# A change to a kernel

A Trainium2 kernel in raw Bass. Each change is traced through the code before it is run; then its result is given, and at the end why.

## The inputs

From the reference program:

~~~python
D_MODEL = 1024
BATCH = 1
SEQ = 256
DEPTH = 2
HEAD_DIM = 64
SWA_HEADS = 6
SWA_KV_HEADS = 2
SWA_WINDOW = 128
SWA_BLOCK = 128
SSD_HEADS = 6
SSD_HEAD_DIM = 64
SSD_D_INNER = SSD_HEADS * SSD_HEAD_DIM
SSD_GROUPS = 2
SSD_STATE = 64
SSD_CONV = 5
SSD_CHUNK = 128
DIFF_HEADS = 4
DIFF_QK_DIM = 32
DIFF_V_DIM = 2 * DIFF_QK_DIM
DIFF_Q_BLOCK = 128
N_ALIBI_HEADS = SWA_HEADS + DIFF_HEADS
A_Q_DIM = SWA_HEADS * HEAD_DIM
A_KV_DIM = SWA_KV_HEADS * HEAD_DIM
SSD_BC_DIM = SSD_GROUPS * SSD_STATE
SSD_CONV_DIM = SSD_D_INNER + 2 * SSD_BC_DIM
SSD_DT_DIM = 2 * SSD_HEADS
DIFF_QK_WIDTH = DIFF_HEADS * 2 * DIFF_QK_DIM
DIFF_V_WIDTH = DIFF_HEADS * DIFF_V_DIM
D_IN = A_Q_DIM + 2 * A_KV_DIM + SSD_D_INNER + SSD_CONV_DIM + SSD_DT_DIM + 2 * DIFF_QK_WIDTH + DIFF_V_WIDTH
D_MIX = A_Q_DIM + SSD_D_INNER + DIFF_V_WIDTH
N_EXPERT_GROUPS = 4
EXPERTS_PER_GROUP = 8
N_EXPERTS = N_EXPERT_GROUPS * EXPERTS_PER_GROUP
EXPERT_TOP_K = 2
D_FF_EXPERT = 512
NORM_EPS = 1e-6
~~~

The reference program's inputs, by name, type and shape:

~~~text
x: float32 [1, 256, 1024]
attn_norm_w: float32 [2, 1024]
w_in: float32 [2, 1024, 2444]
swa_sink: float32 [2, 6]
ssd_conv_w: float32 [2, 5, 640]
ssd_conv_b: float32 [2, 640]
ssd_dt_bias: float32 [2, 2, 6]
ssd_a_log: float32 [2, 2, 6]
ssd_d: float32 [2, 6]
ssd_norm_w: float32 [2, 384]
diff_lambda: float32 [2, 4, 32]
diff_subln_w: float32 [2, 64]
w_out: float32 [2, 1024, 1024]
ffn_norm_w: float32 [2, 1024]
w_router_group: float32 [2, 1024, 4]
b_router_group: float32 [2, 4]
w_router_expert: float32 [2, 1024, 32]
b_router_expert: float32 [2, 32]
w_gate: float32 [2, 32, 1024, 512]
w_up: float32 [2, 32, 1024, 512]
w_down: float32 [2, 32, 512, 1024]
final_norm_w: float32 [1024]
~~~

## The kernel

This version passes the check below. Parts that the changes do not touch are left out, as marked.

~~~python
import math
from contextlib import ExitStack
import concourse.bass as bass
from concourse import mybir
ALU = mybir.AluOpType
ACT = mybir.ActivationFunctionType
AX_X = mybir.AxisListType.X
F32 = mybir.dt.float32
BF16 = mybir.dt.bfloat16
I32 = mybir.dt.int32
P = 128
DEPTH, SEQ, D = 2, 256, 1024
TT = SEQ // P
KC = D // P
EPS = 1e-6
NEG = -1e30
A_H, A_KV, A_D = 6, 2, 64
REP = A_H // A_KV
WINDOW = 128
S_H, S_P, S_N, S_G, TAPS = 6, 64, 64, 2, 5
S_IN = S_H * S_P
S_REP = S_H // S_G
C_H, C_QK, C_V = 4, 32, 64
A_Q, A_K = A_H * A_D, A_KV * A_D
S_CONV = S_IN + 2 * S_G * S_N
CC = S_CONV // P
O_AQ = 0
O_AK = O_AQ + A_Q
O_AV = O_AK + A_K
O_Z = O_AV + A_K
O_XBC = O_Z + S_IN
O_DT = O_XBC + S_CONV
O_CQ = O_DT + 2 * S_H
O_CK = O_CQ + 2 * C_H * C_QK
O_CV = O_CK + 2 * C_H * C_QK
D_IN = O_CV + C_H * C_V
D_MIX = A_Q + S_IN + C_H * C_V
MC = D_MIX // P
SLOPE = [2.0 ** (-8.0 * (i + 1) / (A_H + C_H)) for i in range(A_H + C_H)]
A_SCALE, C_SCALE = A_D ** -0.5, C_QK ** -0.5
W_IN_PIECES = [[(O_XBC, 512)], [(O_XBC + 512, O_CQ - O_XBC - 512), (O_CV, D_IN - O_CV)], [(O_AQ, O_AV)], [(O_AV, O_XBC - O_AV)],
               [(O_CQ, O_CV - O_CQ)]]
IN_WIDTH = [sum(w for _, w in piece) for piece in W_IN_PIECES]
DC = 2 * S_H + C_H * C_V
W_OUT_PIECES = [(0, 512), (512, 512)]
OUT_ROWS = MC // 2
PIECES = len(W_IN_PIECES) + len(W_OUT_PIECES)
PW = 512
NG, EPG = 4, 8
NE = NG * EPG
FF = 512
FC = FF // P
SLOTS = 32
NQ = P // SLOTS
GQ, DQ = FF // NQ, D // NQ
MORE = SEQ // SLOTS - 1
HALF = KC // 2
SUM_ORDER = (0, 2, 3, 1)
CHUNK = KC * PW
RING, LATE, REACH = 8, 3, 7
EDGES = (0, NE - 1)
WEIGHTS = ([("in", n) for n in range(len(W_IN_PIECES))] + [("out", n) for n in range(len(W_OUT_PIECES))]
           + [(part, e) for e in range(NE) for part in (("front", "back", "down") if e in EDGES else ("gate", "up", "down"))])
PLACE = {c: n for n, c in enumerate(WEIGHTS)}
ALL = [(li, part, n) for li in range(DEPTH) for part, n in WEIGHTS]
K_AN, K_FN, K_CW, K_CB = 0, KC, 2 * KC, 2 * KC + CC * TAPS
NCOL = K_CB + CC
ROWS = 3 * 32 + 2 * S_H
R_SN = 0
R_SL = R_SN + S_IN
ROW0 = R_SL + C_V
R_D = 0
R_DTB = R_D + S_H
R_AL = R_DTB + 2 * S_H
R_SK = R_AL + 2 * S_H
R_LP = R_SK + A_H
R_LI = R_LP + 4 * C_QK
R_RB = R_LI + 2
NROW = R_RB + NG + NE
NROUTER = KC + 4
ORDER = """
# ... lines 82 to 90 left out
STEPS = [(name, *map(int, index)) for name, *index in (step.split(".") for step in ORDER.split())]
ON_PE = {"xT", "rs", "xbc", "dc", "cq", "aq", "ak", "cum", "xs", "cB", "cumT", "rows", "aS", "cS", "y", "v", "z", "pT", "ck", "oa", "od",
         "sS", "yn", "oS", "cn", "outA", "outB", "fT", "lg", "seed", "cnt", "rank", "ov"}
ON_DVE = {"xc2", "wt", "cnt", "sq", "xbc", "cq", "aq", "ak", "ck", "par", "lam", "dt", "dta", "conv", "silu", "cum", "cb", "row", "sc", "nm",
          "z", "zs", "y", "sS", "yn", "oS", "cn", "sd", "rs2", "lg", "route", "rank", "ov"}
ON_ACT = {"sq", "rs", "par", "lam", "dta", "cumT", "silu", "seg", "sc", "v", "zs", "yq", "pT", "dc", "oa", "od",
          "xT", "xs", "cb", "sa", "xn2", "route"}
def shared(step):
    return step[0] == "fT"
def on(engine, step):
    if engine == "pe":
        return step[0] in ON_PE
    if shared(step):
        return (step[1] % 2 == 0) == (engine == "act")
    if engine == "dve" and step == ("oS", 0):
        return False
    return step[0] in (ON_DVE if engine == "dve" else ON_ACT)
COUNT = {e: {} for e in ("pe", "act", "dve")}
# ... lines 109 to 112 left out
def piece_of(step):
    kind = step[0]
    if kind in ("outA", "outB"):
        return len(W_IN_PIECES) + (kind == "outB")
    return {"xbc": int(step[-1] == 4), "dc": 1, "aq": 2, "ak": 2, "v": 3, "z": 3, "cq": 4, "ck": 4}.get(kind)
USERS = [[step for step in COUNT["pe"] if piece_of(step) == n] for n in range(PIECES)]
FREED_BY = [steps[-1] for steps in USERS]
HT_USERS = [step for step in COUNT["pe"] if piece_of(step) in range(len(W_IN_PIECES))]
LATE_FREED_BY = [("y", S_H // 2 - 1), ("outB", NQ - 1), ("lg",)]
def freed_when(li, part, n):
    if part in ("in", "out"):
        return (li, 0, PE_PLACE[FREED_BY[n if part == "in" else len(W_IN_PIECES) + n]])
    return (li, 1 + n, {"front": 0, "down": 2}.get(part, 1))
# ... lines 126 to 128 left out
    for li, part, n in ALL:
# ... lines 130 to 142 left out
PE_PLACE = {step: i for i, step in enumerate(COUNT["pe"])}
SLOT_OF, HELD_BY = place_chunks()
TRANSFERS = {c: len(W_IN_PIECES[c[2]]) if c[1] == "in" else 2 if c[1] in ("front", "back") else 1 for c in ALL}
USES = {c: TRANSFERS[c] + sum(TRANSFERS[b] for b in ALL[:i] if SLOT_OF[b] == SLOT_OF[c]) for i, c in enumerate(ALL)}
def reader(step):
    if shared(step):
        return "act" if step[1] % 2 == 0 else "dve"
    return "dve" if step[0] in ("xbc", "cq", "aq", "ak", "ck", "cum", "cb", "z", "sc", "y", "sS", "yn", "oS", "cn", "lg", "cnt", "rank", "ov") else "act"
PE_STEPS = list(COUNT["pe"])
FIRST_OUT = PE_STEPS.index(("outA", 0))
AT = {step: i for i, step in enumerate(STEPS)}
HEAD = [i % A_KV * REP + i // A_KV for i in range(A_H)]
def tenants(step):
    if step[0] == "aS":
        return [("sc", A_KV * step[1] + i) for i in range(A_KV)]
    if step[0] == "cS":
        return [("sc", A_H + 4 * step[1] + i) for i in range(4)]
    if step[0] == "cB":
        return [("cb", g) for g in range(S_G)]
    if step[0] == "rows":
        return [("seg", 2 * step[1] + a, d) for a in range(2) for d in range(2)]
    if step[0] == "oS":
        return [("oS", 1)] * (1 - step[1])
    return [step]
def read_at(tenant):
    at = AT[tenant]
    if tenant[0] == "pT" and tenant[1] >= 2:
        h = tenant[1]
        at = max(at, AT["oa", min(h // 2 - 1, 2)] if h < A_H + 2 else AT["od", 0])
    return at
BANK, HELD = {}, {}
# ... lines 174 to 188 left out
def build_encoder(nc, x_in, cols, rows, w_in, w_out, w_router, w_gate, w_up, w_down, final_w, out):
    with ExitStack() as ctx:
        def sem(name):
            return ctx.enter_context(nc.semaphore(name))
        base = [-(-nc.sbuf_base // 64) * 64]
        def sb(name, shape, dt=F32, at=None):
            size = math.prod(shape[1:]) * (2 if dt == BF16 else 4)
            here = at[0] if at is not None else base[0]
            t = nc.alloc_sbuf_tensor_at(name, shape, dt, offset=here)
            (at if at is not None else base)[0] = here + -(-size // 64) * 64
            return t
# ... lines 200 to 209 left out
        before = sb("before", [P, P])
# ... lines 211 to 215 left out
        distw = sb("distw", [P, TT * P + P])
        iota = sb("iota", [P, SEQ + SLOTS])
        tie = sb("tie", [P, NE])
        prior = sb("prior", [1, 2])
# ... lines 220 to 231 left out
        E = [[sb(f"E{i}{d}", [P, 3, P], at=q) for d in range(2)] for i in range(2)]
# ... lines 233 to 245 left out
        PAD = SEQ + TAPS - 1
# ... lines 247 to 294 left out
        q = [choice]
        Pw = [sb(f"Pw{i}", [P, TT, P], at=q) for i in range(2)]
        m2[0] = max(m2[0], q[0])
        R = sb("R", [P, TT, NE], at=m2)
        W = sb("W", [P, TT, NE], at=m2)
        cnt = sb("cnt", [NE, 2 + MORE], at=m2)
        Pb = [sb(f"Pb{i}", [P, TT, SLOTS], at=m2) for i in range(2)]
        PwT = [sb(f"PwT{i}", [P, TT, P], at=scratch) for i in range(2)]
        PwTx = sb("PwTx", [P, TT, P], at=scratch)
        xg = [sb(f"xg{i}", [P, KC, SLOTS], at=scratch) for i in range(2)]
        ysb = sb("ysb", [P, DQ], at=scratch)
        ysbx = sb("ysbx", [P, DQ], at=scratch)
        th = sb("th", [P, GQ], at=scratch)
        actT = sb("actT", [P, P], at=scratch)
        assert scratch[0] <= x_end
# ... lines 310 to 313 left out
        ps = [ctx.enter_context(nc.psum_tensor(f"ps{i}", [P, 512], F32)) for i in range(8)]
        b_prep, b_gate, b_places, b_y = ps[4], ps[5], ps[6], ps[7]
        done = {e: sem(f"{e}_step_done") for e in ("pe", "act", "dve")}
        consts_ready, x_loaded, params_ready, router_ready = sem("consts_ready"), sem("x_loaded"), sem("params_ready"), sem("router_ready")
        more_cleared, ident_ready = sem("more_cleared"), sem("ident_ready")
        head_landed = sem("head_landed")
        landed = [sem(f"landed{i}") for i in range(RING + LATE)]
        names = ("prep_ready", "gather_mm", "xg_ready", "places_mm", "places_copied", "front_mm", "hidden_mm", "tanh_ready", "actT_ready",
                 "down_mm", "y_copied", "combined")
        M = {n: sem(n) for n in names}
        V = {n: sem("extra_" + n) for n in names}
# ... lines 325 to 327 left out
        NCONST = 17
        def nth(li, who, *steps):
            return li * len(COUNT[who]) + max(COUNT[who][step] for step in steps)
        def chunk(li, part, n):
            slot = SLOT_OF[li, part, n]
            return slot, landed[slot], 16 * USES[li, part, n]
        def gate_half(li, e):
            return 0 if e in EDGES else int(chunk(li, "gate", e)[0] > chunk(li, "up", e)[0]) * GQ
        def passes_before(eng, e):
            return eng.value_load(more[0:1, NE + e:NE + e + 1], min_val=0, max_val=DEPTH * 2 * SEQ // SLOTS)
        def extra_passes(eng, e):
            return eng.value_load(more[0:1, e:e + 1], min_val=0, max_val=MORE)
        left_at = {}
        block = ctx.enter_context(nc.Block())
        @block.sync
        def _(sp_):
            x_v = x_in.rearrange("o (t p) d -> p (o t) d", p=P)
            sp_.dma_start(x[:, :, :], x_v).then_inc(x_loaded, 16)
            def load(li, part, n):
                slot, signal, _ = chunk(li, part, n)
                to = ring[:, slot, :]
                if part == "in":
                    to = to[:, 0:KC * IN_WIDTH[n]].rearrange("p (k n) -> p k n", k=KC)
                    for c0, w in W_IN_PIECES[n][1:]:
                        sp_.dma_start(to[:, :, IN_WIDTH[n] - w:], w_in[li, :, c0:c0 + w].rearrange("(k p) n -> p k n", p=P)
                                      ).then_inc(signal, 16)
                    c0, w = W_IN_PIECES[n][0]
                    to, src = to[:, :, 0:w], w_in[li, :, c0:c0 + w].rearrange("(k p) n -> p k n", p=P)
                    if n == 0:
                        sp_.dma_start(to[:, 0:HALF, :], src[:, 0:HALF, :]).then_inc(head_landed, 16)
                        to, src = to[:, HALF:, :], src[:, HALF:, :]
                elif part == "out":
                    to = to.rearrange("p (c n) -> p c n", c=OUT_ROWS)
                    src = w_out[li, n * OUT_ROWS * P:(n + 1) * OUT_ROWS * P, :].rearrange("(c p) n -> p c n", p=P)
                elif part == "down":
                    src = w_down[li, n, :, :].rearrange("(p c) d -> p (c d)", c=FC)
                    if n == NE - 1:
                        half = FC // 2 * D
                        sp_.dma_start(to[:, 0:half], src[:, 0:half]).then_inc(last_down_half, 16)
                        to, src = to[:, half:], src[:, half:]
                elif part in ("gate", "up"):
                    src = (w_gate if part == "gate" else w_up)[li, n, :, :].rearrange("(p k) f -> p (k f)", k=KC)
                else:
                    k0 = HALF * FF * (part == "back")
                    for h, w in enumerate((w_gate, w_up)):
                        src = w[li, n, :, :].rearrange("(p k) f -> p (k f)", k=KC)[:, k0:k0 + HALF * FF]
                        sp_.dma_start(to[:, h * HALF * FF:(h + 1) * HALF * FF], src).then_inc(signal, 16)
                    return
                sp_.dma_start(to, src).then_inc(signal, 16)
            def wait_freed(li, holder):
                if holder[0] == "late":
# ... lines 379 to 391 left out
                else:
                    sp_.wait_ge(M["down_mm" if part == "down" else "hidden_mm"], li * NE + n + 1)
            def load_params(li):
                sp_.dma_start(colp[:, :], cols[li, :, :]).then_inc(params_ready, 16)
                sp_.dma_start(rowp[:, :], rows[li, ROW0:ROW0 + NROW].partition_broadcast(P)).then_inc(params_ready, 16)
            def load_router(li):
                sp_.dma_start(wr[:, :, :], w_router[li, :, :].rearrange("(k p) n -> p k n", p=P)).then_inc(router_ready, 16)
                for b in range(KC):
                    sp_.dma_start(fnk[b::KC, :], cols[li, :, K_FN + b:K_FN + b + 1].rearrange("(k a) o -> a (k o)", k=KC),
                                  allow_slow_non_contiguous=True
                                  ).then_inc(router_ready, 16)
                sp_.dma_start(snw[:, :], rows[li, R_SN:R_SN + S_IN].rearrange("(c p) -> p c", p=P), allow_slow_non_contiguous=True
                              ).then_inc(router_ready, 16)
                for half in range(2):
                    sp_.dma_start(slw[half * C_V:(half + 1) * C_V, :], rows[li, R_SL:R_SL + C_V].rearrange("(p o) -> p o", o=1),
                                  allow_slow_non_contiguous=True).then_inc(router_ready, 16)
            for li in range(DEPTH):
                for i, (part, n) in enumerate(WEIGHTS):
                    if HELD_BY[li, part, n] is not None:
                        wait_freed(li, HELD_BY[li, part, n])
                    if li == 0 and i == 0:
# ... lines 413 to 429 left out
        def _(pool):
            g = nc.gpsimd
            n = [0]
            def put(ins):
                n[0] += 1
                ins.then_inc(consts_ready, 1)
            def sync():
                pool.wait_ge(consts_ready, n[0])
            g.memset(more[:, :], 0).then_inc(more_cleared, 1)
            g.memset(ident[:, :], 0.0).then_inc(ident_ready, 1)
            pool.wait_ge(ident_ready, 1)
            g.affine_select(out=ident[:, :], in_=ident[:, :], compare_op=ALU.not_equal, fill=1.0, base=0,
                            pattern=[[-1, P]], channel_multiplier=1).then_inc(ident_ready, 1)
            for t in (upto, since, before, ones):
                put(g.memset(t[:, :], 1.0))
            put(g.memset(prior[:, :], 0.0))
            put(g.iota(dist[:, :], pattern=[[-1, TT * P + P]], base=P, channel_multiplier=1,
                       allow_small_or_imprecise_dtypes=True))
            put(g.iota(iota[:, :], pattern=[[1, SEQ + SLOTS]], base=0, channel_multiplier=0,
                       allow_small_or_imprecise_dtypes=True))
            put(g.iota(tie[:, :], pattern=[[-1, NE]], base=64, channel_multiplier=0,
                       allow_small_or_imprecise_dtypes=True))
            sync()
            row = [[1, P]]
            back = [[-1, P]]
            put(g.affine_select(out=upto[:, :], in_=upto[:, :], compare_op=ALU.is_ge, fill=0.0, base=0,
                                pattern=row, channel_multiplier=-1))
            put(g.affine_select(out=since[:, :], in_=since[:, :], compare_op=ALU.is_ge, fill=0.0, base=0,
                                pattern=back, channel_multiplier=1))
            put(g.affine_select(out=before[:, :], in_=before[:, :], compare_op=ALU.is_ge, fill=0.0, base=-1,
                                pattern=row, channel_multiplier=-1))
            put(g.tensor_scalar(distw[:, :], dist[:, :], -1.0, None, ALU.mult))
            sync()
            wide, ediw = [[-1, TT * P + P]], [[1, TT * P + P]]
            put(g.affine_select(out=distw[:, :], in_=distw[:, :], compare_op=ALU.is_ge, fill=0.0, base=P,
                                pattern=wide, channel_multiplier=1))
            put(g.affine_select(out=dist[:, :], in_=dist[:, :], compare_op=ALU.is_ge, fill=0.0, base=-P,
                                pattern=ediw, channel_multiplier=-1))
            sync()
            put(g.tensor_tensor(dist[:, :], dist[:, :], distw[:, :], ALU.add))
            sync()
            put(g.affine_select(out=distw[:, :], in_=dist[:, :], compare_op=ALU.is_ge, fill=NEG, base=P + WINDOW,
                                pattern=wide, channel_multiplier=1))
            sync()
            put(g.affine_select(out=distw[:, :], in_=distw[:, :], compare_op=ALU.is_ge, fill=NEG, base=WINDOW - P,
                                pattern=ediw, channel_multiplier=-1))
            assert n[0] == NCONST
        @block.tensor
        def _(pe):
            mm, tr = nc.tensor.matmul, nc.tensor.transpose
            pe.wait_ge(ident_ready, 2)
            def gather(S, picks):
                for t in range(TT):
                    for j in range(NQ):
                        last = mm(b_prep[j * SLOTS:(j + 1) * SLOTS, 0:DQ], picks[:, t, :], xh[:, t, j * DQ:(j + 1) * DQ],
                                  start=(t == 0), stop=(t == TT - 1))
                last.then_inc(S["gather_mm"], 1)
            def places(S, weighted):
                for t in range(TT):
                    last = tr(b_places[:, t * P:(t + 1) * P], weighted[:, t, :], ident[:, :])
                last.then_inc(S["places_mm"], 1)
            def hidden(S, tokens, li, e):
                if e in EDGES:
                    for half, part in enumerate(("front", "back")):
                        slot, signal, count = chunk(li, part, e)
                        both = ring[:, slot, :].rearrange("p (h n) -> p h n", h=2)
                        pe.wait_ge(signal, count)
                        for k in range(HALF):
                            for j in range(NQ):
                                o = k * FF + j * GQ
                                last = mm(b_gate[j * SLOTS:(j + 1) * SLOTS, 0:2 * GQ], tokens[:, half * HALF + k, :],
                                          both[:, :, o:o + GQ], start=(half + k == 0), stop=(half == 1 and k == HALF - 1))
                        last.then_inc(S["hidden_mm" if half else "front_mm"], 1)
                    return
                (a, a_signal, a_count), (b, b_signal, b_count) = chunk(li, "gate", e), chunk(li, "up", e)
                low, high = min(a, b), max(a, b)
                pe.wait_ge(a_signal, a_count)
                pe.wait_ge(b_signal, b_count)
                for k in range(KC):
                    for j in range(NQ):
                        o = k * FF + j * GQ
                        last = mm(b_gate[j * SLOTS:(j + 1) * SLOTS, 0:2 * GQ], tokens[:, k, :],
                                  ring[:, low:high + 1:high - low, o:o + GQ], start=(k == 0), stop=(k == KC - 1))
                last.then_inc(S["hidden_mm"], 1)
            def down(S, li, e):
                slot, signal, count = chunk(li, "down", e)
                if e == NE - 1:
                    pe.wait_ge(last_down_half, 16 * (li + 1))
                else:
                    pe.wait_ge(signal, count)
                for c in range(FC):
                    if e == NE - 1 and c == FC // 2:
                        pe.wait_ge(signal, count)
                    for j in range(NQ):
                        o = c * D + j * DQ
                        last = mm(b_y[j * SLOTS:(j + 1) * SLOTS, 0:DQ], actT[:, c * SLOTS:(c + 1) * SLOTS],
                                  ring[:, slot, o:o + DQ], start=(c == 0), stop=(c == FC - 1))
                last.then_inc(S["down_mm"], 1)
            def combine(S, places_, y):
                for t in range(TT):
                    for j in range(NQ):
                        r = slice(j * SLOTS, (j + 1) * SLOTS)
                        last = mm(ps[j][:, t * DQ:(t + 1) * DQ], places_[r, t, :], y[r, :],
                                  start=False, stop=False, skip_group_check=True)
                last.then_inc(S["combined"], 1)
            for li in range(DEPTH):
                def piece(n, step=None):
                    part = ("in", n) if n < len(W_IN_PIECES) else ("out", n - len(W_IN_PIECES))
                    slot, signal, count = chunk(li, *part)
                    if n == 0 and step == HT_USERS[0]:
                        pe.wait_ge(head_landed, 16 * (li + 1))
                    elif step is None or step == USERS[n][0]:
                        pe.wait_ge(signal, count)
                    if part[0] == "out":
                        return ring[:, slot, :].rearrange("p (c n) -> p c n", c=OUT_ROWS)
                    return ring[:, slot, 0:KC * IN_WIDTH[n]].rearrange("p (k n) -> p k n", k=KC)
# ... lines 546 to 549 left out
                for s in steps:
# ... lines 551 to 570 left out
                    elif kind in ("xbc", "cq", "aq", "ak", "ck"):
                        w = piece(piece_of(s), s)
                        c = s[1] if len(s) > 1 else 0
                        for k in range(KC):
                            if s == HT_USERS[0]:
                                pe.wait_ge(done["act"], nth(li, "act", ("xT", k // 2)))
                                if k == HALF:
                                    _, rest_landed, count = chunk(li, "in", 0)
                                    pe.wait_ge(rest_landed, count)
                            if kind == "xbc":
                                lhs = w[:, k, (c % 4) * P:(c % 4 + 1) * P]
# ... lines 582 to 701 left out
                    elif kind == "oa":
# ... lines 703 to 705 left out
                        for g in range(A_KV):
                            half = HEAD[A_KV * c + g] % 2
                            for kc in range(TT):
                                last = mm(bank[half * A_D:(half + 1) * A_D, 0:SEQ], vt[:, kc, g * A_D:(g + 1) * A_D],
                                          ptb[g][:, kc, :], start=(kc == 0), stop=(kc == TT - 1))
                    elif kind == "od":
# ... lines 712 to 752 left out
                                          start=False, stop=False, skip_group_check=True)
                    elif kind == "cnt":
                        pe.wait_ge(done["dve"], nth(li, "dve", ("lg",)))
                        for t in range(TT):
                            last = mm(bank[0:NE, 0:1], sel[:, t, :], ones[:, 0:1], start=(t == 0), stop=(t == 1))
                    elif kind == "rank":
                        mm(bank[:, 0:NE], before[:, :], sel[:, 0, :], start=True, stop=True)
                        mm(bank[:, NE:2 * NE], ones[:, :], sel[:, 0, :], start=True, stop=False)
                        last = mm(bank[:, NE:2 * NE], before[:, :], sel[:, 1, :], start=False, stop=True)
                    elif kind == "ov":
                        pe.wait_ge(done["dve"], nth(li, "dve", ("cnt",)))
                        mm(bank[0:1, 0:NE], cnt[:, 1:2], ident[0:NE, 0:NE], start=True, stop=True)
                        last = mm(bank[0:1, NE:2 * NE + 1], cnt[:, 1:2], before[0:NE, 0:NE + 1], start=True, stop=True)
                    if li > 0 and s == HT_USERS[0]:
                        continue
                    last.then_inc(done["pe"], 2 if li > 0 and s == ("rs",) else 1)
                first = li * NE
                pe.wait_ge(done["act"], nth(li, "act", ("xn2",)))
                pe.wait_ge(M["prep_ready"], 2 * first + 1)
                gather(M, Pb[0])
                pe.wait_ge(done["dve"], nth(li, "dve", ("ov",)))
                for e in range(NE):
                    n = first + e + 1
                    pe.br_lt(extra_passes(pe, e), 1, on_true=f"pe_expert_{n}", on_false=f"pe_extra_{n}")
                    left_at[n] = nc.cur_bb
                    nc.switch_bb(f"pe_expert_{n}")
                    pe.wait_ge(M["xg_ready"], n)
                    hidden(M, xg[e % 2], li, e)
                    if e == 0:
                        pe.wait_ge(M["prep_ready"], 2 * first + 2)
                        places(M, Pw[0])
                    if e + 1 < NE:
                        pe.wait_ge(M["prep_ready"], 2 * n + 1)
                        gather(M, Pb[(e + 1) % 2])
                    if e > 0:
                        pe.wait_ge(M["y_copied"], n - 1)
                        pe.wait_ge(M["places_copied"], n - 1)
                        combine(M, PwT[(e - 1) % 2], ysb)
                    pe.wait_ge(M["actT_ready"], n)
                    down(M, li, e)
                    if e + 1 < NE:
                        pe.wait_ge(M["prep_ready"], 2 * n + 2)
                        pe.wait_ge(M["places_copied"], n)
                        places(M, Pw[(e + 1) % 2])
                pe.wait_ge(M["y_copied"], first + NE)
                pe.wait_ge(M["places_copied"], first + NE)
                for j in SUM_ORDER:
                    r = slice(j * SLOTS, (j + 1) * SLOTS)
                    for t in range(TT):
                        last = mm(ps[j][:, t * DQ:(t + 1) * DQ], PwT[(NE - 1) % 2][r, t, :], ysb[r, :],
                                  start=False, stop=False, skip_group_check=True)
                    last.then_inc(bank_summed, 1)
            last_at = nc.cur_bb
            pe.br("pe_experts_over")
            for li in range(DEPTH):
                for e in range(NE):
                    n = li * NE + e + 1
                    nc.switch_bb(f"pe_extra_{n}", parent=left_at[n])
                    more_e = extra_passes(pe, e)
                    prev = passes_before(pe, e)
                    with pe.Fori(0, more_e) as j:
                        i = prev + j + 1
                        pe.wait_ge(V["prep_ready"], 2 * i)
                        gather(V, Pb[(e + 1) % 2])
                        if n > 1:
                            pe.wait_ge(M["places_copied"], n - 1 if e == 0 else n)
                        places(V, Pw[(e + 1) % 2])
                        pe.wait_ge(V["xg_ready"], i)
                        hidden(V, xg[(e + 1) % 2], li, e)
                        if n > 1:
                            pe.wait_ge(M["y_copied"], n - 1)
                        pe.wait_ge(V["actT_ready"], i)
                        down(V, li, e)
                        pe.wait_ge(V["places_copied"], i)
                        pe.wait_ge(V["y_copied"], i)
                        combine(V, PwTx, ysbx)
                    pe.br(f"pe_expert_{n}")
            nc.switch_bb("pe_experts_over", parent=last_at)
        @block.scalar
        def _(act):
            A = nc.scalar.activation
            act.wait_ge(ident_ready, 2)
            A(tmp[:, 0:1], ident[:, 0:1], ACT.Square)
            act.wait_ge(x_loaded, 16)
            def act_tanh(S, li, e, n):
                act.wait_ge(S["hidden_mm"], n)
                o = gate_half(li, e)
                A(th[:, :], b_gate[:, o:o + GQ], ACT.Tanh, scale=0.5).then_inc(S["tanh_ready"], 1)
            def y_copy(S, y, n):
                act.wait_ge(S["down_mm"], n)
                A(y[:, :], b_y[:, 0:DQ], ACT.Copy).then_inc(S["y_copied"], 1)
            def places_copy(S, to, n):
                act.wait_ge(S["places_mm"], n)
                A(to[:, :, :].rearrange("p t c -> p (t c)"), b_places[:, 0:SEQ], ACT.Copy).then_inc(S["places_copied"], 1)
            for li in range(DEPTH):
                if li > 0:
                    act.wait_ge(sums_read_dve, 2 * li)
                for s in STEPS:
                    if not on("act", s):
                        continue
                    kind = s[0]
                    bank = ps[BANK[s]] if s in BANK else None
                    act.drain()
                    if kind in ON_PE:
                        act.wait_ge(done["pe"], nth(li, "pe", s))
                    if kind == "sq":
                        last = A(xn[:, 1, :], x[:, 1, :], ACT.Square, accum_out=root[:, 1:2])
                    elif kind == "sa":
                        j = s[1]
                        cs = slice(j * DQ, (j + 1) * DQ)
                        act.wait_ge(done["dve"], nth(li, "dve", ("xc2", j)))
                        for t in range(TT):
# ... lines 865 to 867 left out
                    elif kind == "xT":
                        if s[1] == 0:
                            act.wait_ge(params_ready, (li + 1) * 16 * 2)
                        for a in range(2):
                            k = 2 * s[1] + a
                            last = A(hT[:, k, :], bank[:, a * SEQ:(a + 1) * SEQ], ACT.Copy, scale=colp[:, K_AN + k:K_AN + k + 1])
                    elif kind == "xn2":
                        act.wait_ge(done["dve"], nth(li, "dve", ("rs2",)))
                        A(fnw[:, :], colp[:, K_FN:K_FN + KC], ACT.Copy)
                        act.wait_ge(done["pe"], nth(li, "pe", ("fT", KC // 2 - 1)))
                        for t in range(TT):
                            last = A(xh[:, t, :], xh[:, t, :], ACT.Copy, scale=st2[:, TT + t:TT + t + 1])
                    elif kind == "par":
                        act.wait_ge(params_ready, (li + 1) * 16 * 2)
# ... lines 882 to 888 left out
                    elif kind == "silu":
                        act.wait_ge(done["dve"], nth(li, "dve", ("conv", s[1]), *([("silu", s[1] - 1)] if s[1] else [])))
                        last = A(tmp[:, 0:SEQ], xc[:, s[1], :], ACT.Tanh)
                    elif kind == "cb":
                        g = s[1]
# ... lines 894 to 898 left out
                    elif kind == "v":
                        act.wait_ge(done["dve"], nth(li, "dve", ("sq",)))
                        for t in range(TT):
                            last = A(vt[:, t, :], bank[:, t * A_K:(t + 1) * A_K], ACT.Copy, scale=root[:, TT + t:TT + t + 1])
                    elif kind == "dc":
                        act.wait_ge(done["dve"], nth(li, "dve", ("sq",)))
                        last = A(dcv[:, s[1], :], bank[:, 0:DC], ACT.Copy, scale=root[:, TT + s[1]:TT + s[1] + 1])
                    elif kind == "zs":
                        act.wait_ge(done["dve"], nth(li, "dve", ("z", s[1]), *(("conv", c) for c in range(CC))))
                        last = A(yT[:, s[1], :], zT[:, s[1], :], ACT.Tanh, scale=0.5)
                    elif kind == "yq":
                        act.wait_ge(done["dve"], nth(li, "dve", ("y", s[1])))
# ... lines 911 to 913 left out
                    elif kind == "seg":
# ... lines 915 to 920 left out
                        for t in range(TT):
                            A(e[:, 2 * t, :], seg_rows[:, t * P:(t + 1) * P], ACT.Relu, bias=cum[:, t, 0, c:c + 1], scale=-1.0)
                        o = (1 - d) * P
                        A(e[:, 1, :], seg_rows[:, o:o + P], ACT.Exp, bias=cum[:, d, 2, c:c + 1])
                        act.drain()
                        last = A(e[:, 0:3:2, :], e[:, 0:3:2, :], ACT.Exp, scale=-1.0)
                    elif kind == "sc":
                        u = s[1]
                        act.wait_ge(done["dve"], nth(li, "dve", ("sc", u)))
                        pb = pbuf[u % 3]
                        for t in range(TT):
                            last = A(pb[:, t, :], pb[:, t, :], ACT.Exp, bias=low[:, u, t:t + 1], scale=-1.0, accum_out=den[:, u, t:t + 1])
                        if u < A_H:
                            last = A(sunk[:, u, :], low[:, u, :], ACT.Exp, bias=rowp[:, R_SK + HEAD[u]:R_SK + HEAD[u] + 1])
# ... lines 935 to 944 left out
                    elif kind == "oa":
                        act.wait_ge(done["pe"], nth(li, "pe", *HT_USERS))
                        for h in HEAD[A_KV * s[1]:A_KV * s[1] + A_KV]:
                            half = slice(h % 2 * A_D, (h % 2 + 1) * A_D)
                            last = A(mixT[half, h // 2, :], bank[half, 0:SEQ], ACT.Copy)
                    elif kind == "od":
                        c = s[1]
# ... lines 952 to 954 left out
                    elif kind == "fT":
                        if s[1] == 0:
                            act.wait_ge(router_ready, (li + 1) * 16 * NROUTER)
                        for a in range(2):
                            k = 2 * s[1] + a
                            last = A(hT2[:, k, :], bank[:, a * SEQ:(a + 1) * SEQ], ACT.Copy, scale=fnk[:, k:k + 1])
                    elif kind == "route":
                        act.wait_ge(done["dve"], nth(li, "dve", ("wt",)))
# ... lines 963 to 967 left out
                for e in range(NE):
                    n = first + e + 1
                    more_e = extra_passes(act, e)
                    with act.If(more_e > 0):
                        prev = passes_before(act, e)
                        with act.Fori(0, more_e) as j:
                            i = prev + j + 1
                            places_copy(V, PwTx, i)
                            act_tanh(V, li, e, i)
                            y_copy(V, ysbx, i)
                    act_tanh(M, li, e, n)
                    if e == 0:
                        places_copy(M, PwT[0], n)
                    y_copy(M, ysb, n)
                    if e + 1 < NE:
                        places_copy(M, PwT[(e + 1) % 2], n + 1)
                for j in (2, 3):
                    act.wait_ge(bank_summed, NQ * li + SUM_ORDER.index(j) + 1)
# ... lines 986 to 990 left out
        def _(dve):
            v = nc.vector
            for half in range(2):
                r = slice(half * A_D, (half + 1) * A_D)
                for c in range(REP):
                    v.memset(qscale[r, c:c + 1], A_SCALE / SLOPE[HEAD[A_KV * c + half]])
                for c in range(2):
                    v.memset(qscale[r, REP + c:REP + c + 1], C_SCALE / SLOPE[A_H + 2 * c + half])
            for half in range(2):
                for a in range(2):
                    v.memset(heads[half * C_V:(half + 1) * C_V, a:a + 1], float(a == half) / C_V)
            dve.wait_ge(x_loaded, 16)
            def rsqrt(s, n, scale):
                dve.drain()
                v.tensor_scalar(s[:, 0:n], s[:, 0:n], scale, EPS, ALU.mult, ALU.add)
                return root_of(s, n)
            def root_of(s, n):
# ... lines 1008 to 1019 left out
                v.scalar_tensor_tensor(y, a, 5.0, y, ALU.add, ALU.mult)
                dve.drain()
                v.tensor_tensor(a, y, y, ALU.mult)
                dve.drain()
                v.scalar_tensor_tensor(b, a, -0.5 * 0.375 ** 3, val, ALU.mult, ALU.mult)
                dve.drain()
                return v.scalar_tensor_tensor(y, b, 1.5 * 0.375, y, ALU.add, ALU.mult)
            RANK0 = iota[:, 1:1 + SLOTS]
            def pick(picks, rank, e, S):
                both = [P, TT, SLOTS]
                return v.tensor_tensor(picks[:, :, :], rank.unsqueeze(1).broadcast_to(both),
                                       R[:, :, e:e + 1].broadcast_to(both), ALU.is_equal).then_inc(S["prep_ready"], 1)
            def weigh(weighted, picks, e, S):
                four = [P, TT, NQ, SLOTS]
                return v.tensor_tensor(weighted[:, :, :].rearrange("p t (j s) -> p t j s", j=NQ),
                                       picks[:, :, :].unsqueeze(2).broadcast_to(four),
                                       W[:, :, e:e + 1].unsqueeze(3).broadcast_to(four), ALU.mult).then_inc(S["prep_ready"], 1)
            def prep(picks, weighted, rank, e, S):
                pick(picks, rank, e, S)
                dve.drain()
                weigh(weighted, picks, e, S)
            def activate(S, li, e, n):
                dve.wait_ge(S["tanh_ready"], n)
                o = gate_half(li, e)
                v.scalar_tensor_tensor(th[:, :], th[:, :], 1.0, b_gate[:, o:o + GQ], ALU.add, ALU.mult)
                dve.drain()
                v.scalar_tensor_tensor(th[:, :], th[:, :], 0.5, b_gate[:, GQ - o:2 * GQ - o], ALU.mult, ALU.mult)
                dve.drain()
                v.transpose(actT[:, :].rearrange("p (c s) -> p c s", c=FC), th[:, :].rearrange("p (q c) -> p c q", c=FC)
                            ).then_inc(S["actT_ready"], 1)
            def tokens_ready(S, to, n):
                dve.wait_ge(S["gather_mm"], n)
                v.transpose(to[:, :, :], b_prep[:, 0:DQ].rearrange("p (q k) -> p k q", k=KC))
                dve.drain()
                v.tensor_tensor(to[:, :, :], to[:, :, :], fnw[:, :].unsqueeze(2).broadcast_to([P, KC, SLOTS]), ALU.mult
                                ).then_inc(S["xg_ready"], 1)
            for li in range(DEPTH):
                if li > 0:
                    dve.wait_ge(sums_read_act, 2 * li)
                for s in STEPS:
                    if not on("dve", s):
                        continue
                    kind = s[0]
                    bank = ps[BANK[s]] if s in BANK else None
                    dve.drain()
                    if kind == "oS":
                        v.tensor_scalar(slwc[:, :], slw[:, :], rowp[:, R_LI + 1:R_LI + 2], None, ALU.mult)
                        first = den[:, A_H::2, :].rearrange("p (c a) t -> p c t a", c=2)
                        v.tensor_tensor(sq0[:, :].rearrange("p (c t a) -> p c t a", c=2, t=TT), first, first, ALU.mult)
                        dve.drain()
                    if kind in ON_PE:
# ... lines 1071 to 1107 left out
                    elif kind in ("xbc", "cq", "aq", "ak", "ck"):
                        dve.wait_ge(done["act"], nth(li, "act", ("rs",)))
                        to = {"xbc": lambda c: xpad[:, c, TAPS // 2:TAPS // 2 + SEQ], "cq": lambda c: cqT[:, c, :],
                              "aq": lambda c: aqT[:, c, :], "ak": lambda: akT[:, :], "ck": lambda c: ckT[:, c, :]}[kind](*s[1:])
                        if kind in ("aq", "cq"):
                            q0 = s[1] + (REP if kind == "cq" else 0)
                            last = v.scalar_tensor_tensor(to, bank[:, 0:SEQ], qscale[:, q0:q0 + 1], root_row[:, :], ALU.mult, ALU.mult)
                        else:
                            last = v.tensor_tensor(to, bank[:, 0:SEQ], root_row[:, :], ALU.mult)
                    elif kind == "dt":
                        n = 2 * S_H
# ... lines 1119 to 1179 left out
                    elif kind == "cb":
# ... lines 1181 to 1183 left out
                        corners = bank[:, :].rearrange("p (b t) -> p b t", b=4)[:, 0:4:3, :]
                        for to, mask in ((CBf[g], upto), (CBb[g], since)):
                            last = v.tensor_tensor(to[:, 0:3:2, :], corners, mask[:, :].unsqueeze(1).broadcast_to([P, 2, P]), ALU.mult)
                    elif kind == "row":
                        _, h, d = s
# ... lines 1189 to 1269 left out
                        def first_key(vals, top, score, key, k):
                            for t in range(TT):
                                v.scalar_tensor_tensor(score[:, t, :], vals[:, t, :], top[:, t:t + 1], tie[:, 0:k], ALU.is_equal, ALU.mult)
                            dve.drain()
                            v.reduce_max(key, score, AX_X)
                            dve.drain()
# ... lines 1276 to 1303 left out
                    elif kind == "cnt":
                        v.tensor_copy(cnt[:, 0:1], bank[0:NE, 0:1])
                        dve.drain()
                        v.tensor_scalar(cnt[:, 2:], iota[0:NE, SLOTS:SEQ:SLOTS], cnt[:, 0:1], None, ALU.is_lt)
                        dve.drain()
                        last = v.tensor_reduce(cnt[:, 1:2], cnt[:, 2:], AX_X, ALU.add)
                    elif kind == "rank":
                        v.scalar_tensor_tensor(R[:, :, 0:NE], bank[:, 0:2 * NE].rearrange("p (t e) -> p t e", t=TT), 1.0,
                                               sel[:, :, :], ALU.add, ALU.mult)
                        dve.drain()
                        pick(Pb[0], RANK0, 0, M)
                        last = v.memset(part[:, 0, 0:1], 0.0)
                    elif kind == "route":
# ... lines 1317 to 1331 left out
                dve.drain()
                tokens_ready(M, xg[0], first + 1)
                v.tensor_tensor(ta[:, :, :], oh[:, 1, :, :], gs[:, 9, :].unsqueeze(2).broadcast_to([P, TT, NE]), ALU.mult)
                v.tensor_tensor(em[:, 0, :, :], oh[:, 0, :, :], gs[:, 8, :].unsqueeze(2).broadcast_to([P, TT, NE]), ALU.mult)
# ... lines 1336 to 1372 left out
def kernel(**inputs):
# ... lines 1374 to 1394 left out
    for name, v in given.items():
        v = np.ascontiguousarray(v)
        arrays[f"in_{name}"] = v
        args.append(nc.dram_tensor(f"in_{name}", v.shape, mybir.dt.from_np(v.dtype), kind="ExternalInput").ap())
    args.append(nc.dram_tensor("out", (1, SEQ, D), F32, kind="ExternalOutput").ap())
# ... lines 1400 to 1402 left out
~~~

## The check

Each version is built for the chip and then run in the instruction-level simulator with its race detector on. The run must end, and the outputs must be finite and agree with the reference within bounds. A version can fail by a data race, a semaphore race, a deadlock, NaN or inf, wrong values, a read of memory that it has not written, or a refusal by the build. The simulator fills memory that was never written with NaN and refuses most reads of bytes that still belong to an earlier tile. The race detector takes semaphore waits and drains, with what follows from them, as order. Queue order serves between TensorE's matmuls and transposes, except in the row-tile case below; on another engine it does not order a compute instruction's write after an earlier compute instruction's read, whatever the distance. It also counts as data races, when nothing orders them, two engines on one PSUM bank and 32-partition quadrant, reads included; two matmuls from different row tiles of one tiling mode into one bank and quadrant; and two Pool instructions in which different Q7 cores both read or both write the same 16 partitions, the cores being counted from each operand's start partition. A wait on an engine's compute instruction covers its earlier compute instructions. Most reads of SBUF or PSUM bytes last written under another tensor's name are refused, padding included.

## Change 1, to the kernel above

~~~diff
--- before.py
+++ after.py
@@ -489,6 +489,7 @@
                     last = tr(b_places[:, t * P:(t + 1) * P], weighted[:, t, :], ident[:, :])
                 last.then_inc(S["places_mm"], 1)
             def hidden(S, tokens, li, e):
+                to = b_gate[:, 2 * GQ:] if S is V else b_gate[:, 0:2 * GQ]
                 if e in EDGES:
                     for half, part in enumerate(("front", "back")):
                         slot, signal, count = chunk(li, part, e)
@@ -497,7 +498,7 @@
                         for k in range(HALF):
                             for j in range(NQ):
                                 o = k * FF + j * GQ
-                                last = mm(b_gate[j * SLOTS:(j + 1) * SLOTS, 0:2 * GQ], tokens[:, half * HALF + k, :],
+                                last = mm(to[j * SLOTS:(j + 1) * SLOTS, :], tokens[:, half * HALF + k, :],
                                           both[:, :, o:o + GQ], start=(half + k == 0), stop=(half == 1 and k == HALF - 1))
                         last.then_inc(S["hidden_mm" if half else "front_mm"], 1)
                     return
@@ -508,7 +509,7 @@
                 for k in range(KC):
                     for j in range(NQ):
                         o = k * FF + j * GQ
-                        last = mm(b_gate[j * SLOTS:(j + 1) * SLOTS, 0:2 * GQ], tokens[:, k, :],
+                        last = mm(to[j * SLOTS:(j + 1) * SLOTS, :], tokens[:, k, :],
                                   ring[:, low:high + 1:high - low, o:o + GQ], start=(k == 0), stop=(k == KC - 1))
                 last.then_inc(S["hidden_mm"], 1)
             def down(S, li, e):
@@ -774,8 +775,8 @@
                 for e in range(NE):
                     n = first + e + 1
                     pe.br_lt(extra_passes(pe, e), 1, on_true=f"pe_expert_{n}", on_false=f"pe_extra_{n}")
-                    left_at[n] = nc.cur_bb
-                    nc.switch_bb(f"pe_expert_{n}")
+                    left_at[n] = nc.cur_bb if e < 3 else left_at[n - 1]
+                    nc.switch_bb(f"pe_expert_{n}", parent=left_at[n])
                     pe.wait_ge(M["xg_ready"], n)
                     hidden(M, xg[e % 2], li, e)
                     if e == 0:
@@ -810,23 +811,57 @@
                     nc.switch_bb(f"pe_extra_{n}", parent=left_at[n])
                     more_e = extra_passes(pe, e)
                     prev = passes_before(pe, e)
-                    with pe.Fori(0, more_e) as j:
-                        i = prev + j + 1
-                        pe.wait_ge(V["prep_ready"], 2 * i)
-                        gather(V, Pb[(e + 1) % 2])
-                        if n > 1:
-                            pe.wait_ge(M["places_copied"], n - 1 if e == 0 else n)
-                        places(V, Pw[(e + 1) % 2])
-                        pe.wait_ge(V["xg_ready"], i)
-                        hidden(V, xg[(e + 1) % 2], li, e)
-                        if n > 1:
-                            pe.wait_ge(M["y_copied"], n - 1)
-                        pe.wait_ge(V["actT_ready"], i)
-                        down(V, li, e)
-                        pe.wait_ge(V["places_copied"], i)
-                        pe.wait_ge(V["y_copied"], i)
-                        combine(V, PwTx, ysbx)
-                    pe.br(f"pe_expert_{n}")
+                    own = 2 <= e < NE - 1
+                    if own:
+                        pe.wait_ge(M["y_copied"], n - 1)
+                        pe.wait_ge(M["places_copied"], n - 1)
+                        combine(M, PwT[(e - 1) % 2], ysb)
+                    def whole(count):
+                        with pe.Fori(0, count) as j:
+                            i = prev + j + 1
+                            pe.wait_ge(V["prep_ready"], 2 * i)
+                            gather(V, Pb[(e + 1) % 2])
+                            if n > 1:
+                                pe.wait_ge(M["places_copied"], n - 1 if e == 0 else n)
+                            places(V, Pw[(e + 1) % 2])
+                            pe.wait_ge(V["xg_ready"], i)
+                            hidden(V, xg[(e + 1) % 2], li, e)
+                            if n > 1:
+                                pe.wait_ge(M["y_copied"], n - 1)
+                            pe.wait_ge(V["actT_ready"], i)
+                            down(V, li, e)
+                            pe.wait_ge(V["places_copied"], i)
+                            pe.wait_ge(V["y_copied"], i)
+                            combine(V, PwTx, ysbx)
+                    if own:
+                        with pe.If(more_e > 1):
+                            whole(more_e - 1)
+                    else:
+                        whole(more_e)
+                    if not own:
+                        pe.br(f"pe_expert_{n}")
+                        continue
+                    i = prev + more_e
+                    pe.wait_ge(V["prep_ready"], 2 * i)
+                    gather(V, Pb[(e + 1) % 2])
+                    pe.wait_ge(M["places_copied"], n)
+                    places(V, Pw[(e + 1) % 2])
+                    pe.wait_ge(V["xg_ready"], i)
+                    hidden(V, xg[(e + 1) % 2], li, e)
+                    pe.wait_ge(M["xg_ready"], n)
+                    hidden(M, xg[e % 2], li, e)
+                    pe.wait_ge(V["actT_ready"], i)
+                    down(V, li, e)
+                    pe.wait_ge(M["prep_ready"], 2 * n + 1)
+                    gather(M, Pb[(e + 1) % 2])
+                    pe.wait_ge(V["places_copied"], i)
+                    pe.wait_ge(V["y_copied"], i)
+                    combine(V, PwTx, ysbx)
+                    pe.wait_ge(M["actT_ready"], n)
+                    down(M, li, e)
+                    pe.wait_ge(M["prep_ready"], 2 * n + 2)
+                    places(M, Pw[(e + 1) % 2])
+                    pe.br_lt(extra_passes(pe, e + 1), 1, on_true=f"pe_expert_{n + 1}", on_false=f"pe_extra_{n + 1}")
             nc.switch_bb("pe_experts_over", parent=last_at)
         @block.scalar
         def _(act):
@@ -836,7 +871,7 @@
             act.wait_ge(x_loaded, 16)
             def act_tanh(S, li, e, n):
                 act.wait_ge(S["hidden_mm"], n)
-                o = gate_half(li, e)
+                o = gate_half(li, e) + 2 * GQ * (S is V)
                 A(th[:, :], b_gate[:, o:o + GQ], ACT.Tanh, scale=0.5).then_inc(S["tanh_ready"], 1)
             def y_copy(S, y, n):
                 act.wait_ge(S["down_mm"], n)
@@ -1041,9 +1076,10 @@
             def activate(S, li, e, n):
                 dve.wait_ge(S["tanh_ready"], n)
                 o = gate_half(li, e)
-                v.scalar_tensor_tensor(th[:, :], th[:, :], 1.0, b_gate[:, o:o + GQ], ALU.add, ALU.mult)
-                dve.drain()
-                v.scalar_tensor_tensor(th[:, :], th[:, :], 0.5, b_gate[:, GQ - o:2 * GQ - o], ALU.mult, ALU.mult)
+                both = b_gate[:, 2 * GQ:] if S is V else b_gate[:, 0:2 * GQ]
+                v.scalar_tensor_tensor(th[:, :], th[:, :], 1.0, both[:, o:o + GQ], ALU.add, ALU.mult)
+                dve.drain()
+                v.scalar_tensor_tensor(th[:, :], th[:, :], 0.5, both[:, GQ - o:2 * GQ - o], ALU.mult, ALU.mult)
                 dve.drain()
                 v.transpose(actT[:, :].rearrange("p (c s) -> p c s", c=FC), th[:, :].rearrange("p (q c) -> p c q", c=FC)
                             ).then_inc(S["actT_ready"], 1)
~~~

### Trace

1. The hunks in order:
 - `hidden` gains `to`: columns 256:512 of `b_gate` (ps[5]) when `S is V`, otherwise 0:256. GQ = 512/4 = 128.
 - Both matmul forms in `hidden` write through `to`.
 - The main PE loop alters `left_at` and gives `switch_bb` a parent.
 - The extra blocks with 2 <= e < 31 combine expert e-1 early, loop over `more_e - 1` passes, then interleave the last extra pass with the expert's main pass and branch to expert n+1 or its extra block.
 - `act_tanh` adds 256 to its offset for V.
 - `activate` reads through `both`.

2. Shapes. `to` is [128, 256]; `to[j*32:(j+1)*32, :]` is [32, 256] at partitions 0, 32, 64, 96. The moving operand is two runs of 128, so 256 columns. ps[5] is [128, 512] F32: 2048 bytes per partition, one bank. V fills bytes 1024..2047 and M bytes 0..1023. For V, ACT reads at 256 or 384. DVE's `both[:, o:o+128]` and `both[:, 128-o:256-o]` select the two halves for o = 0 or 128. Column indices are right.

3. Does M's `start=(k == 0)` spoil V's sums? The Trainium skill's PSUM page says that such a first matmul clears written-bits over the bank in its quadrants, but not data. V's group has already issued its last matmul (k = 7), and TensorE matmuls complete in program order, so its values stay. Closed by that rule.

4. Control flow. From `pe_expert_2` (e = 1) PE branches on e = 2, n = 3, to `pe_expert_3` or `pe_extra_3`. The own block `pe_extra_3` performs the work of `pe_expert_3` and ends with the branch for n = 4. Thus `pe_expert_4` has two predecessors, and `left_at[4] = left_at[3]` names the block from which both paths come. At e = 30, n = 31, the own block branches to `pe_expert_32` or `pe_extra_32`; e = 31 is not own, uses `whole(more_e)` and returns to `pe_expert_32`. For li = 1, e = 0 takes `nc.cur_bb` afresh. No skipped target is visible.

5. Are any M contributions lost or doubled? In own block e = 2, `combine(M, PwT[1], ysb)` adds expert 1 after `y_copied >= 2` and `places_copied >= 2`. The block then issues M hidden, gather for e = 3, down and places for e = 3. Expert 2's combine is left to `pe_expert_4` or to the start of `pe_extra_4`, and each waits for `y_copied >= 3`. At e = 31 `pe_expert_32` combines expert 30. Each increment of `hidden_mm`, `down_mm`, `gather_mm`, `places_mm` and `combined` occurs once per expert.

6. Pass counts. With `more_e = 1`, `pe.If(more_e > 1)` skips the loop and i = prev + 1. With `more_e = 3`, the loop covers prev+1 and prev+2 and the tail uses prev+3. ACT's Fori uses the same indices. Counts match.

7. Do the shared SBUF tiles survive the interleaving? `th` and `actT` are single. ACT's sequence is `places_copy(V)`, `act_tanh(V)`, `y_copy(V)`, then `act_tanh(M)`. `y_copy(V)` waits for V `down_mm`, which follows V `actT_ready`; so M's tanh rewrites `th` only after V's activation, and M's activation rewrites `actT` only after `down(V)`. `b_y` is protected by PE's `y_copied` V wait before `down(M)`, and `b_places` by `places_copied` V before the next `places(M)`. These close. The DVE expert loop is left out, so its exact waits cannot be checked.

8. Does the split of `b_gate` protect V while M is written? The tail reads
 `hidden(V, xg[(e + 1) % 2], li, e)`
 `pe.wait_ge(M["xg_ready"], n)`
 `hidden(M, xg[e % 2], li, e)`
 with `pe.wait_ge(V["actT_ready"], i)` only afterwards. For e = 2, i = prev+1, the last V matmul raises V `hidden_mm`. ACT then runs `A(th, b_gate[:, 256:384] or [:, 384:512], Tanh)` over all four quadrants; DVE follows with two reads of the same bank. Meanwhile PE's M matmuls write ps[5] columns 0:256 in quadrants 0 to 3. The addresses are disjoint, but the Trainium skill's PSUM page says that two engines on one bank and quadrant collide even at disjoint columns.

9. Could a wait in between order them? Inside `hidden(M)` the weight waits `a_count` and `b_count` were already met by `hidden(V)`, which uses the same chunks. The remaining wait is M `xg_ready >= n`. Could DVE post that only after V's activation? In the old block `gather(V)` overwrites `b_prep`, the bank that `tokens_ready(M, n)` reads, behind only V `prep_ready`; the gather for n was issued earlier in `pe_expert_{n-1}`. That passing order needs DVE to have finished reading `b_prep` for M before it posts V's preparation. M tokens are therefore taken before the V pass, and `xg_ready` cannot stand for V's later activation. Even without that, the wait says nothing about a later ACT read.

10. What formerly closed this? The old block waited for V `actT_ready` before `down(V)`, and M hidden came only after the loop. Since `activate` posts `actT_ready` after both its reads and after `tanh_ready`, both readers were then done. The new order puts M's 32 matmuls ahead of that wait. Nothing in `act_tanh(V)` or `activate(V)` waits for M `hidden_mm`, so no order in the other direction exists.

11. When is it met? In any expert 2..30 with `more_e >= 1`, that is, more than 32 tokens. The routing data are not printed. With 256 tokens, two picks and 32 experts, the mean is 16; a skew past 32 is plausible for some expert over two layers, but not proved. If no such expert occurs, the block never runs.

12. Weighing: indices, counts, flow and SBUF reuse hold on the printed lines. The first fault is expected to be PE writing ps[5] for M while ACT, then DVE, read V's half of that bank. Splitting columns gives no separation by bank. The forecast is a data race in the form of a PSUM bank conflict; the chance of passing rests mainly on the routing never entering an own block.

Verdict before the run: it fails with a data race (chance of passing: 10 in 100).

### Result

The version failed with a data race.

~~~text
PsumBankConflict: PSUM bank conflict (core 0): Activation READ(ps5) and the earlier PE WRITE(ps5) both use PSUM bank 5, partitions 0-31, and nothing orders them: the earlier instruction is PE instruction #1435 and engine Activation is only synchronized with PE instructions through #1426.
Prior Instruction I-11087 :  PE Matmult out=[dt.float32@ps5_set:[[512, 32], [1, 256]]] in=[dt.float32@ring_69_set+25600:[[45056, 128], [16384, 2], [1, 128]], dt.float32@xg0_139_set+64:[[256, 128], [1, 32]]] start_tensor_calc=False stop_tensor_calc=False tile_size=(128, 32) tile_position=(0, 0) 
Current Instruction I-25102 : ACT Activation wait:S[extra_hidden_mm]>=R[Activation_tmp_25097] out=[dt.float32@th_143_set:[[128, 128], [1, 128]]] in=[dt.float32@ps5_set+256:[[512, 128], [1, 128]], 0, 0.5, 0] func=ActivationFunctionType.Tanh  update:S[extra_tanh_ready]++1
~~~

## Trying a fix

Step 8 found it: the message's Activation READ(ps5) at +256 is V's Tanh, and PE Matmult I-11087 writes M's columns 0:256 of bank 5, partitions 0-31. V's sums need another bank; ps[7], idle until `down(V)`, keeps the intended overlap.

~~~diff
--- before.py
+++ after.py
@@ -490,5 +490,5 @@
                 last.then_inc(S["places_mm"], 1)
             def hidden(S, tokens, li, e):
-                to = b_gate[:, 2 * GQ:] if S is V else b_gate[:, 0:2 * GQ]
+                to = b_y[:, 2 * GQ:] if S is V else b_gate[:, 0:2 * GQ]
                 if e in EDGES:
                     for half, part in enumerate(("front", "back")):
@@ -873,5 +873,5 @@
                 act.wait_ge(S["hidden_mm"], n)
                 o = gate_half(li, e) + 2 * GQ * (S is V)
-                A(th[:, :], b_gate[:, o:o + GQ], ACT.Tanh, scale=0.5).then_inc(S["tanh_ready"], 1)
+                A(th[:, :], (b_y if S is V else b_gate)[:, o:o + GQ], ACT.Tanh, scale=0.5).then_inc(S["tanh_ready"], 1)
             def y_copy(S, y, n):
                 act.wait_ge(S["down_mm"], n)
@@ -1077,5 +1077,5 @@
                 dve.wait_ge(S["tanh_ready"], n)
                 o = gate_half(li, e)
-                both = b_gate[:, 2 * GQ:] if S is V else b_gate[:, 0:2 * GQ]
+                both = b_y[:, 2 * GQ:] if S is V else b_gate[:, 0:2 * GQ]
                 v.scalar_tensor_tensor(th[:, :], th[:, :], 1.0, both[:, o:o + GQ], ALU.add, ALU.mult)
                 dve.drain()
~~~

M's matmuls now write ps[5] while V's readers use ps[7]; `down(V)` already waits for V `actT_ready`. The new risk is V's hidden write meeting an older `y_copy`: later passes wait for V `y_copied`, and M `places_copied >= n` follows ACT's copy of n-1. At e = 0 the layer's end waits for `y_copied`. The left-out DVE waits remain the main risk, such as a deadlock in the reordered tail. Chance of passing: 82 in 100.

The patched version passed the check.

The run confirms that three bank changes suffice; the patched version was not run on a chip. They cure the fault without an added wait and keep the overlap, giving up only the split of ps[5]. "V's sums need another bank" is too strong: V `actT_ready` before `hidden(M)` would also order the pair. No deadlock arose. The DVE expert loop is left out, so that its waits fit the reordered tail rests on the run and not on the printed lines. The printed code reaches V's hidden sums only through `hidden`, `act_tanh` and `activate`, and the patch changes all three.

## Why change 1 failed

The deciding rule, from the Trainium skill's PSUM page and the check, is that two engines conflict by bank and quadrant, whatever the columns. Before the change, PE passed the wait for V `actT_ready`, which comes after both V readers, before it reached M's `hidden`. On a chip, overlapping accesses would raise `PSUM_COLLISION` and mostly give the reader wrong data, by that page; this kernel was not run on a chip.

The trace in hindsight. Step 8 decided it, and step 10 named the wait that had ordered the pair. One slip in step 5 does not touch the fault: M `combined` does not rise once per expert, because the last expert's sums post `bank_summed`, so it rises 31 times a layer.

Step 9's claim about when M `xg_ready` is posted rests partly on the left-out DVE expert loop; the message confirms that nothing ordered the pair. Step 11's open doubt is settled: an own block was entered, and the `xg0` operand of an M matmul makes e even. The DVE reads named in step 8 were likely exposed too, but the message does not name them; the patched version moves them to ps[7] with ACT's read. The trace named no separate second fault, and the run of the patched version showed none.

To carry over. When a reordering may let two engines access PSUM at the same time, reads included, check that the accesses lie in different banks or quadrants, or that a wait orders one after the other. Disjoint columns of one bank do not separate them.
